# A change to a kernel

A Trainium2 kernel in raw Bass. Each change is traced through the code before it is run; then its result is given, and at the end why.

## The inputs

From the reference program:

~~~python
D_MODEL = 1024
BATCH = 1
SEQ = 256
DEPTH = 2
BRANCH_WIDTH = 512
N_BRANCHES = 3
HEAD_DIM = 64
NSA_HEADS = BRANCH_WIDTH // HEAD_DIM
NSA_KV_GROUPS = 2
NSA_GROUP = NSA_HEADS // NSA_KV_GROUPS
NSA_WIDTH = NSA_HEADS * HEAD_DIM
CMP_LEN = 32
CMP_STRIDE = 16
SLC_BLOCK = 64
SLC_TOPN = 16
WINDOW = 512
CMP_HIDDEN = 256
Q_BLOCK = 128
CONV_WIDTH = BRANCH_WIDTH
CONV_K = 3
RET_HEADS = 4
RET_HEAD_DIM = BRANCH_WIDTH // RET_HEADS
RET_WIDTH = RET_HEADS * RET_HEAD_DIM
RET_CHUNK = 128
ROPE_BASE = 10000.0
D_FF = 3584
N_EXPERTS = 8
TOP_K = 2
N_DENSE = (DEPTH + 1) // 2
N_MOE = DEPTH // 2
LN_EPS = 1e-5
ALPHA = (2.0 * DEPTH) ** 0.25
BETA = (8.0 * DEPTH) ** -0.25
SPLIT_SIZES = (NSA_WIDTH, 6 * NSA_KV_GROUPS * HEAD_DIM, 3 * NSA_HEADS,
               CONV_WIDTH, CONV_WIDTH, CONV_WIDTH,
               RET_WIDTH, RET_WIDTH, RET_WIDTH, RET_WIDTH,
               N_BRANCHES * D_MODEL)
IN_COLS = sum(SPLIT_SIZES)
_drawn_inputs = setup_inputs
def setup_inputs(seed: int = 0) -> dict:
    key = jax.random.key(seed)
    ks = jax.random.split(key, 24)
    f32 = jnp.float32
    def nrm(k, shape, scale):
        return jax.random.normal(k, shape, f32) * scale
    L = DEPTH
    return {
        "x": nrm(ks[0], (BATCH, SEQ, D_MODEL), 1.0),
        "w_in": nrm(ks[1], (L, D_MODEL, IN_COLS), D_MODEL ** -0.5),
        "cmp_pos": nrm(ks[2], (L, 2, CMP_LEN, HEAD_DIM), 0.1),
        "cmp_w1": nrm(ks[3], (L, 2, CMP_LEN * HEAD_DIM, CMP_HIDDEN), (CMP_LEN * HEAD_DIM) ** -0.5),
        "cmp_b1": nrm(ks[4], (L, 2, CMP_HIDDEN), 0.01),
        "cmp_w2": nrm(ks[5], (L, 2, CMP_HIDDEN, HEAD_DIM), CMP_HIDDEN ** -0.5),
        "cmp_b2": nrm(ks[6], (L, 2, HEAD_DIM), 0.01),
        "conv_w": nrm(ks[7], (L, CONV_K, CONV_WIDTH), CONV_K ** -0.5),
        "ret_gn_g": 1.0 + nrm(ks[8], (L, RET_WIDTH), 0.01),
        "ret_gn_b": nrm(ks[9], (L, RET_WIDTH), 0.01),
        "w_br": nrm(ks[10], (L, N_BRANCHES, BRANCH_WIDTH, D_MODEL), BETA * BRANCH_WIDTH ** -0.5),
        "w_out": nrm(ks[11], (L, D_MODEL, D_MODEL), BETA * D_MODEL ** -0.5),
        "ln1_g": 1.0 + nrm(ks[12], (L, D_MODEL), 0.01),
        "ln1_b": nrm(ks[13], (L, D_MODEL), 0.01),
        "ln2_g": 1.0 + nrm(ks[14], (L, D_MODEL), 0.01),
        "ln2_b": nrm(ks[15], (L, D_MODEL), 0.01),
        "ffn_gate": nrm(ks[16], (N_DENSE, D_MODEL, D_FF), D_MODEL ** -0.5),
        "ffn_up": nrm(ks[17], (N_DENSE, D_MODEL, D_FF), D_MODEL ** -0.5),
        "ffn_down": nrm(ks[18], (N_DENSE, D_FF, D_MODEL), BETA * D_FF ** -0.5),
        "moe_router": nrm(ks[19], (N_MOE, D_MODEL, N_EXPERTS), D_MODEL ** -0.5),
        "moe_gate": nrm(ks[20], (N_MOE, N_EXPERTS, D_MODEL, D_FF), D_MODEL ** -0.5),
        "moe_up": nrm(ks[21], (N_MOE, N_EXPERTS, D_MODEL, D_FF), D_MODEL ** -0.5),
        "moe_down": nrm(ks[22], (N_MOE, N_EXPERTS, D_FF, D_MODEL), BETA * D_FF ** -0.5),
    }
def setup_inputs(seed=0):
    import zlib
    import numpy as np
    out = dict(_drawn_inputs(seed))
    spreads = {}
    factors = {'cmp_pos': 8.0,
     'cmp_b1': 41.564,
     'cmp_b2': 37.054,
     'ret_gn_g': 34.754,
     'ret_gn_b': 33.178,
     'ln1_g': 2.925,
     'ln2_g': 3.163,
     'ln2_b': 2.989,
     'ln1_b': 4.248}
    for name, (base, spread) in spreads.items():
        noise = np.random.default_rng([zlib.crc32(name.encode()), seed]).standard_normal(out[name].shape)
        drawn = base * np.exp(spread * noise) if base else spread * noise
        out[name] = __import__('jax').numpy.asarray(drawn.astype(out[name].dtype))
    for name, factor in factors.items():
        out[name] = (out[name] * factor).astype(out[name].dtype)
    return out
~~~

## The kernel

This version passes the check below. Parts that the changes do not touch are left out, as marked.

~~~python
from contextlib import ExitStack
import numpy as np
import concourse.bass as bass
from concourse import mybir
F32 = mybir.dt.float32
F32R = mybir.dt.float32r
BF16 = mybir.dt.bfloat16
I32 = mybir.dt.int32
U32 = mybir.dt.uint32
ALU = mybir.AluOpType
ACT = mybir.ActivationFunctionType
AX_X = mybir.AxisListType.X
P = 128
D = 1024
T = 256
TT = T // P
L = 2
DK = D // P
WB = 512
DH = 64
# ... lines 21 to 25 left out
CH = 256
RH = 4
RD = WB // RH
FF = 3584
NB = FF // 512
NE = 8
NX = (2 * T) // (P + 1)
NI = NE + NX
# ... lines 34 to 37 left out
SUB = 2048
MIX = 46
FFN = 6 * NB
LAYER = MIX + FFN
MOE0 = LAYER + MIX
RING = 3
# ... lines 44 to 46 left out
SB = 2
TB = 4
YB = 6
MB = 7
ZM = 79
NORM_BANKS = (0, 1, 6, 7)
SCATTER = (MB, TB, TB + 1, YB)
# ... lines 54 to 70 left out
C_W = C_ONES + NC
# ... lines 72 to 87 left out
    def link(self, ins):
        self.mark(ins)
        self.wait()
def trunk(nc, wstream, x, consts, constb, small, ln, router, out):
    with ExitStack() as ctx:
# ... lines 93 to 97 left out
        w_hi = sb("w_hi", [P, RING, SUB], F32R)
        w_lo = sb("w_lo", [P, RING, SUB], F32R)
# ... lines 100 to 103 left out
        X = sb("X", [P, TT, D])
# ... lines 105 to 128 left out
        cst = sb("cst", [P, C_W])
# ... lines 130 to 136 left out
        route = sb("route", [P, 640])
        items = sb("items", [P, TT, NI + 1, 2])
        table = sb("table", [1, 16], I32)
# ... lines 140 to 142 left out
        PS = ctx.enter_context(nc.psum_tensor("PS", [P, 8, 512], F32))
# ... lines 144 to 147 left out
        iota = cst[:, C_IOTA:C_IOTA + P]
        iota8 = cst[:, C_IOTA8:C_IOTA8 + NE]
# ... lines 150 to 154 left out
        before = cb[:, B_LT:B_LT + P]
# ... lines 156 to 165 left out
        y_e = bufC[:, :, :].rearrange("p a t -> p (a t)")
        pick = rv[:, 0, 0:TT * P].rearrange("p (t s) -> p t s", t=TT)
        pickw = rv[:, 0, TT * P:2 * TT * P].rearrange("p (t s) -> p t s", t=TT)
        pickwT = rv[:, 1, 0:T]
        acc = merged[:, :, :].rearrange("p a t -> p (a t)").rearrange("p (t d) -> p t d", t=TT)
        xe_hi = xT_hi[:, :, 0:P]
        xe_lo = xT_lo[:, :, 0:P]
# ... lines 173 to 180 left out
        sub_used = sem("sub_used")
# ... lines 182 to 200 left out
        wr_hi_rdy, wr_rdy, log_ps, logT_rdy, log2_ps, cnt_in, cnt_ps, table_rdy = (
            sem(n) for n in ("wr_hi_rdy", "wr_rdy", "log_ps", "logT_rdy", "log2_ps", "cnt_in", "cnt_ps", "table_rdy"))
        router_exp, router_exped = sem("router_exp"), sem("router_exped")
        pick_rdy, pickw_rdy, gather_ps, xe_hi_rdy, xe_rdy, wt_ps, wt_rdy = (
            sem(n) for n in ("pick_rdy", "pickw_rdy", "gather_ps", "xe_hi_rdy", "xe_rdy", "wt_ps", "wt_rdy"))
        esilu_rdy, ehid_rdy, et_ps, ehT_hi, ehT_rdy, y_rdy, scat_ps, acc_rdy = (
            sem(n) for n in ("esilu_rdy", "ehid_rdy", "et_ps", "ehT_hi", "ehT_rdy", "y_rdy", "scat_ps", "acc_rdy"))
# ... lines 208 to 211 left out
        def raw_half(slot, half):
            return raw[:, slot, half * SUB:(half + 1) * SUB]
        block = ctx.enter_context(nc.Block())
        @block.sync
        def _(sp):
# ... lines 217 to 219 left out
            def tile(slot, src, index):
                sp.wait_ge(lo_done, 2 * index - 2 * RING + 2)
                sp.dma_start(raw[:, slot], src).then_inc(landed[slot], 16)
            with sp.Fori(0, rest // RING) as i:
                for c in range(RING):
                    t = i * RING + (RING + c)
                    tile(c, wstream[bass.ds(t, 1)].rearrange("a p c -> (a p) c"), t)
            for t in range(RING + rest // RING * RING, NTILES):
                tile(t % RING, wstream[t], t)
            sp.wait_ge(table_rdy, 1)
            extra = sp.value_load(table[0:1, NX:NX + 1], min_val=0, max_val=NX)
            with sp.If(extra > 0):
                with sp.Fori(0, extra) as i:
                    e = sp.value_load(table[0:1, bass.ds(i, 1)], min_val=0, max_val=NE - 1)
                    with sp.Fori(0, ITEM_TILES // RING) as b:
                        for c in range(RING):
                            t = e * ITEM_TILES + b * RING + (MOE0 // 2 + c)
                            tile((NTILES + c) % RING, wstream[bass.ds(t, 1)].rearrange("a p c -> (a p) c"),
                                 i * ITEM_TILES + b * RING + (NTILES + c))
            for c in range(2):
                tile((NTILES + c) % RING, wstream[c], extra * ITEM_TILES + (NTILES + c))
        @block.tensor
        def _(pe):
            mm = nc.tensor.matmul
            def sub_ready(s):
                pe.wait_ge(lo_done, s + 1)
            def fm_unit(bank, slot, chunks, rhs_hi, rhs_lo, nk, cols):
                for n, c in enumerate(chunks):
                    o = PS[:, bank, n * T:(n + 1) * T]
                    for k in range(nk):
                        at = slice(k * cols + c * P, k * cols + (c + 1) * P)
                        wh, wl = w_hi[:, slot, at], w_lo[:, slot, at]
                        mm(o, wh, rhs_hi[:, k, :], start=(k == 0), stop=False)
# ... lines 253 to 265 stand in the diff
                return last
            def to_features(n):
                for t in range(TT):
                    if n == 0:
                        pe.wait_ge(x_in, 16)
                    else:
                        pe.wait_ge(norm_rdy, TT * (n - 1) + t + 1)
                    for k in range(DK):
                        last = nc.tensor.transpose(PS[:, NORM_BANKS[2 * t + k // 4], (k % 4) * P:(k % 4 + 1) * P],
                                                   X[:, t, k * P:(k + 1) * P], ident)
                        if k % 4 == 3:
                            last.then_inc(norm_ps, 1)
            def mixer(l):
# ... lines 279 to 284 left out
                def proj(s, u):
                    sub_ready(base + s)
                    unit_free(u)
                    fm_unit(PA[u % 2], (base + s) % RING, (0,) if u == 5 else (0, 1), xT_hi, xT_lo, DK, 2 * P).then_inc(sub_used, 1)
                def compress(s):
# ... lines 290 to 293 left out
                    slot = (base + s) % RING
                    o = PS[0:ZM, YB, kv * CH:(kv + 1) * CH]
                    for j in range(8):
# ... lines 297 to 299 left out
                        wh, wl = (w[:, slot, j * CH:(j + 1) * CH] for w in (w_hi, w_lo))
                        mm(o, z(z_hi), wh, start=(jj == 0), stop=False)
                        mm(o, z(z_hi), wl, start=False, stop=False)
                        last = mm(o, z(z_lo), wh, start=False, stop=(jj == 15))
                    last.then_inc(sub_used, 1)
# ... lines 305 to 401 left out
                def ret_scores(h):
                    bank = SB + h % 2
# ... lines 404 to 408 left out
                    mm(PS[:, bank, T:T + P], rkT[:, h, P:T], rqT[:, h, P:T], start=True, stop=True).then_inc(rs_ps, 1)
                def ret_sums(h):
# ... lines 411 to 413 left out
                    b, cols = h % 2, slice(h * P, (h + 1) * P)
# ... lines 415 to 426 left out
                def branch(s, b):
# ... lines 428 to 433 left out
                    for n in range(2):
# ... lines 435 to 437 left out
                        last.then_inc(half_unit if n == 0 else sub_used, 1)
                def project_out(s):
# ... lines 440 to 443 left out
                    def lhs(k, t):
                        c = (k + 4) % DK
                        return act_hi[:, c, t * P:(t + 1) * P], act_lo[:, c, t * P:(t + 1) * P]
                    tm_block([(SB + half, 0, 0), (TB + half, 1, 0)], (base + s) % RING, lhs,
                             range(4 * kh, 4 * kh + 4), 512, kh == 0, kh == 1).then_inc(sub_used, 1)
# ... lines 449 to 494 left out
            def dense():
                f0 = MIX
                def up(b, s, which, first=False):
                    banks = (0, 1) if which == "gate" else (6, 7)
                    for n in range(2):
                        sub_ready(s + n)
                        if not first:
                            pe.wait_ge(silu_rdy if which == "gate" else hid_ff, b * 2 + (n - 1))
                        fm_unit(banks[n], (static[0] + n) % RING, (0, 1), xT_hi, xT_lo, DK,
                                2 * P).then_inc(sub_used, 1)
                    static[0] += 2
                def down(b, s, first, final):
                    for n in range(2):
                        sub_ready(s + n)
                        pe.wait_ge(hT_rdy, 2 * b + n + 1)
                        def lhs(k, t):
                            return act_hi[:, k, t * P:(t + 1) * P], act_lo[:, k, t * P:(t + 1) * P]
                        tm_block([(SB + 2 * t + c, t, 512 * c) for t in range(TT) for c in range(2)],
                                 (static[0] + n) % RING, lhs, (2 * n, 2 * n + 1), 1024, first and n == 0,
                                 final and n == 1).then_inc(sub_used, 1)
# ... lines 515 to 521 left out
                with pe.Fori(1, NB - 1) as b:
# ... lines 523 to 526 left out
                b = NB - 1
                up(b, f0 + 2 + 6 * b, "up")
                down(b, f0 + 4 + 6 * b, False, True)
            def router_logits():
                pe.wait_ge(xT_rdy, TT * 2 * 4)
                pe.wait_ge(wr_rdy, 1)
                for k in range(DK):
                    mm(PS[:, 0, 0:T], wr_hi[:, k, :], xT_hi[:, k, :], start=(k == 0), stop=False)
                    mm(PS[:, 0, 0:T], wr_hi[:, k, :], xT_lo[:, k, :], start=False, stop=False)
                    last = mm(PS[:, 0, 0:T], wr_lo[:, k, :], xT_hi[:, k, :], start=False, stop=(k == DK - 1))
                last.then_inc(log_ps, 1)
                pe.wait_ge(logT_rdy, 1)
                for t in range(TT):
                    last = nc.tensor.transpose(PS[:, 1, t * NE:(t + 1) * NE], logT[:, t * P:(t + 1) * P],
                                               ident[0:NE, 0:NE])
                last.then_inc(log2_ps, 1)
                pe.wait_ge(cnt_in, 1)
                m = [chosen_b[:, t, :] for t in range(TT)]
                mm(PS[:, 0, 0:NE], before, m[0], start=True, stop=True)
                mm(PS[:, 0, NE:2 * NE], before, m[1], start=True, stop=False)
# ... lines 547 to 572 stand in the diff
                        last = nc.tensor.transpose(PS[:, YB, c * P:(c + 1) * P], hidden_e[:, c * P:(c + 1) * P], ident)
                    last.then_inc(et_ps, 1)
                def up(s, at):
                    for h in range(2):
                        up_half(s + h, at + h, 1, h)
                def down(n, s, at, first, final):
                    pe.wait_ge(ehT_rdy, n + 1)
                    for h in range(2):
                        sub_ready(s + h)
                        tm_block([(SB + c, 0, 512 * c) for c in range(2)], (at + h) % RING, lhs_h,
                                 (2 * h, 2 * h + 1), 1024, first and h == 0, final and h == 1).then_inc(sub_used, 1)
# ... lines 584 to 600 stand in the diff
                    body(i * NB, s0 + 2, MOE0 + 2, True)
                    with pe.Fori(1, NB - 1) as b:
# ... lines 603 to 617 stand in the diff
            mixer(0)
            to_features(1)
            dense()
            to_features(2)
            mixer(1)
            to_features(3)
            router_logits()
            experts()
        @block.scalar
        def _(act):
            activate = nc.scalar.activation
            chain = Chain(act, act_chain)
            def split(at, k=0):
                if at % 2 == 0:
                    act.wait_ge(landed[at // 2 % RING], (k + (at // 6 + 1)) * 16)
                if at >= RING:
                    act.wait_ge(sub_used, k * 6 + (at - RING + 1))
                activate(w_hi[:, at % RING], raw_half(at // 2 % RING, at % 2), ACT.Copy).then_inc(hi_done, 1)
            def norm(n):
                if n:
                    act.wait_ge(var_rdy, n)
                    activate(rstd[:, 0:TT], mv[:, 0:TT, 1], ACT.Sqrt, bias=eps[:, :]).then_inc(std_rdy, 1)
                if n < 4:
                    for b in range(4):
                        act.wait_ge(norm_ps, 4 * n + b + 1)
                        t, c = divmod(b, 2)
                        activate(xT_hi[:, 4 * c:4 * c + 4, t * P:(t + 1) * P],
                                 PS[:, NORM_BANKS[b], :].rearrange("p (k t) -> p k t", k=4),
                                 ACT.Copy).then_inc(xT_hi_rdy, 1)
            def load_norm(n):
                act.dma_start(lnp[:, :, :], ln[n - 1].partition_broadcast(P)).then_inc(lnp_in, 16)
            def mixer(l):
# ... lines 650 to 652 left out
                def after(s):
# ... lines 654 to 657 left out
                    act.wait_ge(sub_used, base + s + 1)
                    if s < 2:
                        activate(qT[:, 2 * s:2 * s + 2], pa(s), ACT.Copy).then_inc(act_free, 1)
                    elif s == 2:
                        for kv in range(2):
                            activate(zg_hi[:, 3 * kv + 2, :], sm[:, l, S_POS + kv * P:S_POS + (kv + 1) * P], ACT.Copy)
# ... lines 664 to 668 left out
                    elif s == 3:
# ... lines 670 to 673 left out
                        activate(vT[:, 0, :], pa(3)[:, 1, :], ACT.Copy).then_inc(act_free, 1)
                    elif s == 9:
                        activate(ngT[:, :], pa(5)[0:3 * NH, 0, :], ACT.Tanh, scale=0.5).then_inc(act_free, 1)
                    elif s == 7:
                        activate(hid[0:ZM, :], PS[0:ZM, YB, :], ACT.Copy).then_inc(hid_rdy, 1)
                    elif s in (10, 11):
                        c = 2 * (s - 10)
                        activate(bufA[:, c:c + 2], pa(s), ACT.Copy).then_inc(act_free, 1)
                    elif s == 15:
                        act.wait_ge(dve_free, unit_count(NU - 1, "dve") * l + unit_count(U_CONV_B + 1, "dve"))
                        activate(act_hi[:, 0:4], bufC[:, :, :], ACT.Copy).then_inc(yB_hi, 1)
                    elif s in (20, 21):
                        c = 2 * (s - 20)
                        act.wait_ge(yB_lo, l + 1)
                        activate(rvT[:, c:c + 2], pa(s), ACT.Copy).then_inc(act_free, 1)
                    elif s in (22, 23):
                        c = 2 * (s - 22)
                        activate(rg[:, c:c + 2], pa(s), ACT.Copy).then_inc(act_free, 1)
                    else:
# ... lines 693 to 702 left out
                        activate(G[:, c:c + 2], pa(u), ACT.Tanh, scale=0.5).then_inc(act_free, 1)
                def merged_hi(half):
                    for n in range(2):
# ... lines 706 to 708 left out
                        activate(act_hi[:, s:s + 2], merged[:, c:c + 2], ACT.Copy, scale=0.5).then_inc(m_hi, 1)
                def exps(j):
                    kind, qt, g, a = STEPS[j]
                    act.wait_ge(max_rdy, NS * l + j + 1)
                    if kind == "cmp":
                        activate(cprob[:, :, :], cprob[:, :, :], ACT.Exp, scale=DH ** -0.5).then_inc(exp_rdy, 1)
# ... lines 715 to 722 left out
                def drain_transposes(j):
                    kind, qt, g, a = STEPS[j]
                    act.wait_ge(pt_ps, NS * l + j + 1)
                    if kind == "cmp":
                        activate(cprobT[0:NC, 0:512], PS[0:NC, TB, :], ACT.Copy).then_inc(ptA_rdy, 1)
                    else:
                        activate(probT[:, 0:512], PS[:, TB, :], ACT.Copy).then_inc(ptA_rdy, 1)
                def drain_group(j):
                    kind, qt, g, a = STEPS[j]
                    act.wait_ge(av_ps, 8 * l + sum(s[0] == "full" for s in STEPS[:j + 1]))
                    activate(act_hi[:, 4 + 2 * g:6 + 2 * g, qt * P:(qt + 1) * P],
                             PS[:, YB, 0:2 * P].rearrange("p (c t) -> p c t", c=2), ACT.Copy).then_inc(yA_hi, 1)
# ... lines 735 to 742 left out
                for s in range(MIX):
# ... lines 744 to 747 left out
                    if s == 10:
                        act.wait_ge(vt_ps, l + 1)
                        activate(V[:, :, :, :].rearrange("p a t c -> p (a t c)"), PS[:, MB, :], ACT.Copy)
                        activate(gate[:, :, :].rearrange("p t c -> p (t c)"), PS[:, TB, 0:TT * 24], ACT.Copy,
                                 bias=0.5, scale=0.5).then_inc(v_rdy, 1)
# ... lines 753 to 761 left out
                    if s in (22, 24):
                        t = (s - 22) // 2
                        act.wait_ge(rvt_ps, TT * l + t + 1)
                        activate(rv[:, t, :], PS[:, MB, :], ACT.Copy).then_inc(rv_rdy, 1)
                    if s == RET0:
                        load_norm(2 * l + 1)
                    if s == RET0 + 1:
                        act.wait_ge(rs_ps, RH * (l + 1))
                        activate(rkT, rg[:, :, :], ACT.Tanh, scale=0.5).then_inc(tanh_rdy, 1)
                        act.wait_ge(gvar_rdy, l + 1)
                        activate(rstd[:, 0:8], mv[:, 0:8, 1], ACT.Sqrt, bias=eps[:, :]).then_inc(gstd_rdy, 1)
                    if s == RET0 + 2:
                        act.wait_ge(yC_rdy, l + 1)
                        activate(act_hi[:, 0:4], bufC[:, :, :], ACT.Copy).then_inc(yC_hi, 1)
            def dense():
                f0 = MIX
                def silu_half(b, s, n, first=False):
                    act.wait_ge(sub_used, s + 1)
                    if not first:
                        act.wait_ge(hid_ff, b * 2 + (n - 1))
                    activate(silu[:, 2 * n:2 * n + 2], PS[:, n, :].rearrange("p (c t) -> p c t", c=2),
                             ACT.Silu).then_inc(silu_rdy, 1)
                def hidden_half(b, n):
                    act.wait_ge(hid_ff, b * 2 + (n + 1))
                    activate(act_hi[:, 2 * n:2 * n + 2], hidden[:, 2 * n:2 * n + 2], ACT.Copy).then_inc(hT_hi_rdy, 1)
                def body(b, k, at):
                    for c in range(6):
                        if c < 2:
                            hidden_half(b, c)
                        elif c < 4:
                            silu_half(b + 1, k * 6 + (at + c), c - 2)
                        split(at + c + RING, k)
                for n in range(2):
                    silu_half(0, f0 + n, n, True)
                    split(f0 + n + RING)
                body(0, 0, f0 + 2)
                with act.Fori(1, NB - 1) as b:
                    body(b, b - 1, f0 + 8)
                for c in range(4):
                    if c < 2:
# ... lines 802 to 809 stand in the diff
                        activate(xe_hi[:, 4 * c:4 * c + 4, :], PS[:, TB + c, :].rearrange("p (k t) -> p k t", k=4),
                                 ACT.Copy).then_inc(xe_hi_rdy, 1)
                def silu_block(n, s):
                    act.wait_ge(sub_used, s + 1)
                    activate(silu_e, PS[:, 0, :], ACT.Silu).then_inc(esilu_rdy, 1)
                def hidden_block(n):
                    act.wait_ge(et_ps, n + 1)
# ... lines 817 to 832 stand in the diff
                    with act.Fori(1, NB - 1) as b:
                        body(i * NB + b, i * NB + b, s0 + b * 6 + 2)
# ... lines 835 to 842 stand in the diff
                    activate(y_e, PS[:, SB:SB + 2, :].rearrange("p a c -> p (a c)"), ACT.Copy).then_inc(y_rdy, 1)
            act.dma_start(X[:, :, :], x.rearrange("(t p) d -> p t d", p=P)).then_inc(x_in, 16)
            act.dma_start(cst[:, :], consts).then_inc(const_in, 16)
            act.dma_start(cstf, constb).then_inc(const_in, 16)
            act.dma_start(sm[:, :, :], small.rearrange("l p c -> p l c")).then_inc(const_in, 16)
            for s in range(RING):
                split(s)
            act.wait_ge(const_rdy, 1)
            norm(0)
            mixer(0)
            norm(1)
            act.wait_ge(norm_rdy, TT)
            load_norm(2)
# ... lines 856 to 863 left out
            activate(wr_hi, wr, ACT.Copy).then_inc(wr_hi_rdy, 1)
            act.wait_ge(log_ps, 1)
            activate(logT, PS[0:NE, 0, 0:T], ACT.Copy).then_inc(logT_rdy, 1)
            act.wait_ge(router_exp, 1)
            activate(route[:, 96:98], route[:, 98:100], ACT.Exp).then_inc(router_exped, 1)
# ... lines 869 to 875 left out
        def _(dve):
            v = nc.vector
            chain = Chain(dve, dve_chain)
            def split(at, k=0):
                dve.wait_ge(hi_done, k * 6 + (at + 1))
                v.tensor_tensor(w_lo[:, at % RING], raw_half(at // 2 % RING, at % 2), w_hi[:, at % RING],
                                ALU.subtract).then_inc(lo_done, 1)
            def norm(n):
                if n:
                    if n < 4:
                        dve.wait_ge(sub_used, (MIX, LAYER, MOE0)[n - 1])
# ... lines 887 to 904 left out
                    for t in range(TT):
                        chain.link(v.scalar_tensor_tensor(X[:, t, :], src[:, t, :], mv[:, t, 0:1], lnp[:, 0, :],
                                                          ALU.subtract, ALU.mult))
                        v.scalar_tensor_tensor(X[:, t, :], X[:, t, :], rstd[:, t:t + 1], lnp[:, 1, :], ALU.mult,
                                               ALU.add).then_inc(norm_rdy, 1)
                if n < 4:
                    for b in range(4):
# ... lines 912 to 914 left out
                        v.tensor_tensor(xT_lo[at], PS[:, NORM_BANKS[b], :].rearrange("p (k t) -> p k t", k=4),
                                        xT_hi[at], ALU.subtract).then_inc(xT_rdy, 1)
            def mixer(l):
# ... lines 918 to 929 left out
                def rotary(dst, u):
# ... lines 931 to 934 left out
                    v.tensor_tensor(tmp[64:128], pa(u)[0:64], sin[0:64], ALU.mult).then_inc(dve_free, 1)
                    dve.wait_ge(dve_free, unit_count(NU - 1, "dve") * l + unit_count(u, "dve"))
                    v.tensor_tensor(dst, dst, tmp[:, :, :], ALU.add).then_inc(rot_rdy, 1)
                def gated(u, b, c):
                    g = G[:, c % 4:c % 4 + 2]
                    if b == FIRST_BRANCH:
                        v.scalar_tensor_tensor(merged[:, c:c + 2], g, 1.0, pa(u), ALU.add,
                                               ALU.mult).then_inc(dve_free, 1)
                        return
                    v.scalar_tensor_tensor(tmp[:, :, :], g, 1.0, pa(u), ALU.add, ALU.mult).then_inc(dve_free, 1)
                    dve.wait_ge(dve_free, unit_count(NU - 1, "dve") * l + unit_count(u, "dve"))
                    o = merged[:, c:c + 2]
                    if b == LAST_BRANCH:
                        v.tensor_tensor(o, o, tmp[:, :, :], ALU.add).then_inc(m_rdy, 1)
# ... lines 949 to 951 left out
                def after(s):
                    dve.wait_ge(lo_done, base + s + RING)
                    if s in (2, 8, 12, 13, 14, 15, 16, 17, 18, 19):
                        dve.wait_ge(sub_used, base + s + 1)
# ... lines 956 to 971 left out
                    elif s in (12, 13):
                        c = 2 * (s - 12)
                        dve.wait_ge(act_free, unit_count(NU - 1, "act") * l + unit_count(U_CONV_C + s - 12, "act"))
                        v.tensor_tensor(bufB[:, c:c + 2, 2:T + 2], pa(s - 4), bufA[:, c:c + 2],
                                        ALU.mult).then_inc(dve_free, 1)
# ... lines 977 to 980 left out
                    elif s in (14, 15):
# ... lines 982 to 984 left out
                        if s == 15:
                            dve.wait_ge(yB_hi, l + 1)
                            v.tensor_tensor(act_lo[:, 0:4], bufC[:, :, :], act_hi[:, 0:4],
                                            ALU.subtract).then_inc(yB_lo, 1)
# ... lines 989 to 992 left out
                    elif BRANCH0 <= s < OUT0:
# ... lines 994 to 997 left out
                        for m in range(2):
# ... lines 999 to 1001 left out
                            else:
                                dve.wait_ge(sub_used, base + s + 1)
                            dve.wait_ge(act_free, unit_count(NU - 1, "act") * l + unit_count(u - 2, "act"))
                            gated(u, b, 4 * half + 2 * m)
                        if b == LAST_BRANCH:
                            for m in range(2):
# ... lines 1008 to 1010 left out
                                v.scalar_tensor_tensor(act_lo[:, q:q + 2], merged[:, c:c + 2], 0.5,
                                                       act_hi[:, q:q + 2], ALU.mult, ALU.subtract).then_inc(m_lo, 1)
                def maxima(j):
                    kind, qt, g, a = STEPS[j]
                    dve.wait_ge(s_ps, NS * l + j + 1)
                    if kind == "cmp":
# ... lines 1017 to 1020 left out
                        v.tensor_tensor(cprob[:, :, :].rearrange("p (b i) n -> p b i n", b=2), s,
                                        top.unsqueeze(3).broadcast_to([P, 2, NH // 2, NC]),
                                        ALU.subtract).then_inc(max_rdy, 1)
# ... lines 1024 to 1027 left out
                    v.tensor_scalar(stat[:, 8:8 + NR], stat[:, 0:NR], -DH ** -0.5, None,
                                    ALU.mult).then_inc(max_rdy, 1)
                def normalise(j):
# ... lines 1031 to 1035 left out
                    if kind == "cmp":
# ... lines 1037 to 1044 left out
                        v.tensor_tensor(cprob[:, :, :], cprob[:, :, :],
                                        stat[:, 40:40 + NH].unsqueeze(2).broadcast_to([P, NH, NC]),
                                        ALU.mult).then_inc(prob_rdy, 1)
# ... lines 1048 to 1053 left out
                    v.tensor_tensor(prob[:, :, 0:w], prob[:, :, 0:w],
                                    stat[:, 40:40 + NR].unsqueeze(2).broadcast_to([P, NR, w]),
                                    ALU.mult).then_inc(prob_rdy, 1)
                def drain_transposes(j):
# ... lines 1058 to 1061 left out
                    if kind == "cmp":
                        v.tensor_copy(cprobT[0:NC, 512:1024], PS[0:NC, TB + 1, :]).then_inc(ptD_rdy, 1)
                    else:
                        v.tensor_copy(probT[:, 512:1024], PS[:, TB + 1, :]).then_inc(ptD_rdy, 1)
                def drain_group(j):
# ... lines 1067 to 1069 left out
                    v.tensor_tensor(act_lo[at], PS[:, YB, 0:2 * P].rearrange("p (c t) -> p c t", c=2), act_hi[at],
                                    ALU.subtract).then_inc(yA_lo, 1)
                def decayed(h):
# ... lines 1073 to 1077 left out
                    v.tensor_tensor(inn[:, b, T:T + P], PS[:, SB + b, T:T + P], decay[:, h, 0:P],
                                    ALU.mult).then_inc(inn_rdy, 1)
# ... lines 1080 to 1094 left out
                def retained():
# ... lines 1096 to 1103 left out
                    v.scalar_tensor_tensor(bufC[:, :, :], bufC[:, :, :], 0.5, rkT, ALU.mult,
                                           ALU.mult).then_inc(yC_rdy, 1)
                    dve.wait_ge(yC_hi, l + 1)
                    v.tensor_tensor(act_lo[:, 0:4], bufC[:, :, :], act_hi[:, 0:4], ALU.subtract).then_inc(yC_lo, 1)
# ... lines 1108 to 1143 left out
            def dense():
                f0 = MIX
                def hidden_half(b, s, n):
                    dve.wait_ge(sub_used, s + 1)
                    dve.wait_ge(silu_rdy, b * 2 + (n + 1))
                    v.tensor_tensor(hidden[:, 2 * n:2 * n + 2], PS[:, 6 + n, :].rearrange("p (c t) -> p c t", c=2),
                                    silu[:, 2 * n:2 * n + 2], ALU.mult).then_inc(hid_ff, 1)
                    dve.wait_ge(hT_hi_rdy, b * 2 + (n + 1))
                    v.tensor_tensor(act_lo[:, 2 * n:2 * n + 2], hidden[:, 2 * n:2 * n + 2], act_hi[:, 2 * n:2 * n + 2],
                                    ALU.subtract).then_inc(hT_rdy, 1)
# ... lines 1154 to 1161 left out
                with dve.Fori(1, NB - 1) as b:
                    body(b, b - 1, f0 + 8)
                for c in range(4):
                    if c < 2:
                        hidden_half(NB - 1, f0 + FFN - 4 + c, c)
                    split(f0 + FFN - 4 + c + RING)
            def routing():
                def at(a, n, k):
                    return route[:, a:a + n * k].rearrange("p (n k) -> p n k", n=n)
                lg, mx, ix, m1, m2, ch = (at(16 * n, TT, NE) for n in range(6))
                link = chain.link
                dve.wait_ge(wr_hi_rdy, 1)
                v.tensor_tensor(wr_lo, wr, wr_hi, ALU.subtract).then_inc(wr_rdy, 1)
                v.tensor_scalar(acc, X[:, :, :], ALPHA, None, ALU.mult).then_inc(acc_rdy, 1)
                link(v.memset(items[:, :, NI, :], -1.0))
                dve.wait_ge(log2_ps, 1)
                link(v.tensor_copy(lg, PS[:, 1, 0:TT * NE].rearrange("p (n k) -> p n k", n=TT)))
# ... lines 1179 to 1185 left out
                io = iota8.unsqueeze(1).broadcast_to([P, TT, NE])
                def wide(a):
                    return a.broadcast_to([P, TT, NE])
                v.tensor_tensor(m1, io, wide(ix[:, :, 0:1]), ALU.is_equal)
                link(v.tensor_tensor(m2, io, wide(ix[:, :, 1:2]), ALU.is_equal))
                v.tensor_tensor(chosen_b[:, :, :], m1, m2, ALU.add).then_inc(cnt_in, 1)
                v.tensor_tensor(ch, m1, m2, ALU.add)
                v.tensor_tensor(route[:, 98:100], mx[:, :, 1], mx[:, :, 0], ALU.subtract).then_inc(router_exp, 1)
                dve.wait_ge(router_exped, 1)
                e, s, p1, p2 = (route[:, a:a + 2] for a in (96, 100, 102, 104))
                link(v.tensor_scalar(s, e, 1.0, None, ALU.add))
                link(v.reciprocal(p1, s))
                link(v.tensor_tensor(p2, e, p1, ALU.mult))
                w1, w2 = at(112, TT, NE), at(128, TT, NE)
                v.tensor_tensor(w1, m1, wide(p1.unsqueeze(2)), ALU.mult)
                link(v.tensor_tensor(w2, m2, wide(p2.unsqueeze(2)), ALU.mult))
                pos, wgt = items[:, :, 0:NE, 0], items[:, :, 0:NE, 1]
                v.tensor_tensor(wgt, w1, w2, ALU.add)
                dve.wait_ge(cnt_ps, 1)
                po = at(144, TT, NE)
# ... lines 1206 to 1247 stand in the diff
                    v.tensor_tensor(hidden_e, PS[:, 1, :], silu_e, ALU.mult).then_inc(ehid_rdy, 1)
                def lower(n):
                    dve.wait_ge(ehT_hi, n + 1)
                    v.tensor_tensor(hT_lo, PS[:, YB, :], hT_hi, ALU.subtract).then_inc(ehT_rdy, 1)
                def body(n, k, s):
# ... lines 1253 to 1263 stand in the diff
                        last = v.tensor_scalar(pickw[:, t, :], iota, items[:, t, bass.ds(i, 1), 0],
                                               items[:, t, bass.ds(i, 1), 1], ALU.is_equal, ALU.mult)
                    last.then_inc(pickw_rdy, 1)
                    dve.wait_ge(gather_ps, i * 2 + 2)
# ... lines 1268 to 1273 stand in the diff
                    k = i * NB + (NB - 1)
# ... lines 1275 to 1292 stand in the diff
            v.tensor_copy(cb[:, :], cstf).then_inc(const_rdy, 1)
            for s in range(RING):
                split(s)
            norm(0)
            mixer(0)
            norm(1)
            dense()
            norm(2)
            mixer(1)
            norm(3)
            routing()
            experts()
            norm(4)
def host_layout(a):
# ... lines 1307 to 1313 left out
    for l in range(L):
        w = a["w_in"][l]
        q, kv, ng, rest = w[:, :512], w[:, 512:1280], w[:, 1280:1304], w[:, 1304:]
        ngp = np.zeros((D, 256), np.float32)
        ngp[:, :24] = ng
        conv_b, conv_c, conv_h = rest[:, :512], rest[:, 512:1024], rest[:, 1024:1536]
        ret, mg = rest[:, 1536:3584], rest[:, 3584:].reshape(D, 3, D)
        first = list(cut(np.concatenate([q, kv, ngp], 1), DK))
        subs += first[:4]
        for kv_ in range(2):
            w1 = a["cmp_w1"][l, kv_].reshape(16, P, CH)
            for h in range(2):
                subs.append(w1[8 * h:8 * h + 8].transpose(1, 0, 2).reshape(P, SUB))
        subs += first[4:]
        subs += list(cut(np.concatenate([conv_c, conv_h, conv_b, ret], 1), DK))
        for b in (1, 0, 2):
            g = cut(mg[:, b], DK)
            br = [rows(a["w_br"][l, b][:, c * 512:(c + 1) * 512], 4).reshape(P, SUB) for c in range(2)]
            subs += [g[0], g[1], br[0], g[2], g[3], br[1]]
        for c in range(2):
            wo = rows(a["w_out"][l][:, c * 512:(c + 1) * 512], DK)
# ... lines 1335 to 1367 left out
    for l in range(L):
# ... lines 1369 to 1372 left out
        w2 = a["cmp_w2"][l].reshape(2, 2, P, DH)
# ... lines 1374 to 1394 left out
        at = C_DEC + 256 * h
# ... lines 1396 to 1430 left out
~~~

## The check

Each version is built for the chip and then run in the instruction-level simulator with its race detector on. The run must end, and the outputs must be finite and agree with the reference within bounds. A version can fail by a data race, a semaphore race, a deadlock, NaN or inf, wrong values, a read of memory that it has not written, or a refusal by the build. The simulator fills memory that was never written with NaN and refuses most reads of bytes that still belong to an earlier tile.

## Change 1, to the kernel above

~~~diff
--- before.py
+++ after.py
@@ -253,13 +253,13 @@
                         mm(o, wh, rhs_lo[:, k, :], start=False, stop=False)
                         last = mm(o, wl, rhs_hi[:, k, :], start=False, stop=(k == nk - 1))
                 return last
-            def tm_block(outs, slot, lhs, ks, cols, first, final):
+            def tm_block(outs, slot, lhs, ks, cols, first, final, at=0):
                 for bank, tok, c0 in outs:
                     o = PS[:, bank, :]
                     for n, k in enumerate(ks):
                         lh, ll = lhs(k, tok)
-                        wh = w_hi[:, slot, n * cols + c0:n * cols + c0 + 512]
-                        wl = w_lo[:, slot, n * cols + c0:n * cols + c0 + 512]
+                        w0 = (at + n) * cols + c0
+                        wh, wl = w_hi[:, slot, w0:w0 + 512], w_lo[:, slot, w0:w0 + 512]
                         mm(o, lh, wh, start=(first and n == 0), stop=False)
                         mm(o, lh, wl, start=False, stop=False)
                         last = mm(o, ll, wh, start=False, stop=(final and n == len(ks) - 1))
@@ -547,26 +547,31 @@
                 mm(PS[:, 0, NE:2 * NE], ones, m[0], start=False, stop=True)
                 mm(PS[:, 0, 2 * NE:3 * NE], ones, m[0], start=True, stop=False)
                 mm(PS[:, 0, 2 * NE:3 * NE], ones, m[1], start=False, stop=True).then_inc(cnt_ps, 1)
-            def gather(i):
-                pe.wait_ge(pick_rdy, i + 1)
-                for k in range(DK):
+            def gather(i, ks=range(DK)):
+                if ks[0] == 0:
+                    pe.wait_ge(pick_rdy, i + 1)
+                for k in ks:
                     for t in range(TT):
                         last = mm(PS[:, TB + k // 4, (k % 4) * P:(k % 4 + 1) * P], X[:, t, k * P:(k + 1) * P],
                                   pick[:, t, :], start=(t == 0), stop=(t == TT - 1))
                     if k % 4 == 3:
                         last.then_inc(gather_ps, 1)
             def experts():
+                gather(0)
                 pe.wait_ge(table_rdy, 1)
                 n_items = pe.value_load(table[0:1, NX + 1:NX + 2], min_val=NE, max_val=NI)
-                gather(0)
                 def lhs_x(k, t):
                     return xe_hi[:, k, :], xe_lo[:, k, :]
                 def lhs_h(k, t):
                     return hT_hi[:, k * P:(k + 1) * P], hT_lo[:, k * P:(k + 1) * P]
-                def up_half(s, at, bank, n):
+                def up_half(s, at, bank, n, middle=None):
                     sub_ready(s)
-                    tm_block([(bank, 0, 0)], at % RING, lhs_x, range(4 * n, 4 * n + 4), 512, n == 0,
-                             n == 1).then_inc(sub_used, 1)
+                    for m in range(2):
+                        last = tm_block([(bank, 0, 0)], at % RING, lhs_x, range(4 * n + 2 * m, 4 * n + 2 * m + 2), 512,
+                                        n == 0 and m == 0, n == 1 and m == 1, at=2 * m)
+                        if m == 0 and middle:
+                            middle()
+                    last.then_inc(sub_used, 1)
                 def hidden_transposes(n):
                     pe.wait_ge(ehid_rdy, n + 1)
                     for c in range(4):
@@ -584,17 +589,24 @@
                 def body(n, s, at, first=False):
                     up(s, at)
                     pe.wait_ge(esilu_rdy, n + 1)
-                    up_half(s + 2, at + 2, 0, 0)
-                    hidden_transposes(n)
+                    up_half(s + 2, at + 2, 0, 0, lambda: hidden_transposes(n))
                     up_half(s + 3, at + 3, 0, 1)
                     down(n, s + 4, at + 4, first, False)
+                def scatter(i):
+                    pe.wait_ge(wt_rdy, i + 1)
+                    pe.wait_ge(y_rdy, i + 1)
+                    for n in range(4):
+                        t, c = divmod(n, 2)
+                        mm(PS[:, SCATTER[n], :], pickwT[:, t * P:(t + 1) * P],
+                           y_e[:, c * 512:(c + 1) * 512], start=True, stop=True).then_inc(scat_ps, 1)
                 with pe.Fori(0, n_items) as i:
                     s0 = i * FFN + MOE0
                     pe.wait_ge(xe_rdy, i * 2 + 2)
                     up_half(s0, MOE0, 0, 0)
                     up_half(s0 + 1, MOE0 + 1, 0, 1)
+                    scatter(i)
                     pe.wait_ge(pickw_rdy, i + 1)
-                    pe.wait_ge(acc_rdy, i * 4 + 1)
+                    pe.wait_ge(acc_rdy, i * 4 + 2)
                     for t in range(TT):
                         last = nc.tensor.transpose(PS[:, MB, t * P:(t + 1) * P], pickw[:, t, :], ident)
                     last.then_inc(wt_ps, 1)
@@ -603,15 +615,12 @@
                         body(i * NB + b, s0 + b * 6 + 2, MOE0 + 2)
                     n = i * NB + (NB - 1)
                     up(s0 + (FFN - 4), MOE0 + 2)
-                    gather(i + 1)
+                    gather(i + 1, range(DK // 2))
                     hidden_transposes(n)
+                    gather(i + 1, range(DK // 2, DK))
                     down(n, s0 + (FFN - 2), MOE0 + 4, False, True)
-                    pe.wait_ge(wt_rdy, i + 1)
-                    pe.wait_ge(y_rdy, i + 1)
-                    for n in range(4):
-                        t, c = divmod(n, 2)
-                        mm(PS[:, SCATTER[n], :], pickwT[:, t * P:(t + 1) * P],
-                           y_e[:, c * 512:(c + 1) * 512], start=True, stop=True).then_inc(scat_ps, 1)
+                pe.wait_ge(xe_rdy, n_items * 2 + 2)
+                scatter(n_items)
             pe.wait_ge(const_in, 16 * 3)
             pe.wait_ge(const_rdy, 2)
             to_features(0)
@@ -802,8 +811,6 @@
                         hidden_half(NB - 1, c)
                     split(f0 + FFN - 4 + c + RING)
             def experts():
-                act.wait_ge(table_rdy, 1)
-                n_items = act.value_load(table[0:1, NX + 1:NX + 2], min_val=NE, max_val=NI)
                 def gather(i):
                     for c in range(2):
                         act.wait_ge(gather_ps, i * 2 + (c + 1))
@@ -817,16 +824,21 @@
                     activate(hT_hi, PS[:, YB, :], ACT.Copy).then_inc(ehT_hi, 1)
                 def body(n, k, s):
                     for c in range(6):
+                        if c == 2:
+                            hidden_block(n)
+                        split(MOE0 + 2 + c + RING, k)
                         if c == 3:
-                            hidden_block(n)
                             silu_block(n + 1, s + c)
-                        split(MOE0 + 2 + c + RING, k)
+                activate(y_e, cst[:, 0:D], ACT.Copy, scale=0.0).then_inc(y_rdy, 1)
                 gather(0)
+                act.wait_ge(table_rdy, 1)
+                n_items = act.value_load(table[0:1, NX + 1:NX + 2], min_val=NE, max_val=NI)
+                activate(pickwT, cst[:, 0:T], ACT.Copy, scale=0.0).then_inc(wt_rdy, 1)
                 with act.Fori(0, n_items) as i:
                     s0 = i * FFN + MOE0
                     split(MOE0 + RING, i * NB)
+                    split(MOE0 + 1 + RING, i * NB)
                     silu_block(i * NB, s0 + 1)
-                    split(MOE0 + 1 + RING, i * NB)
                     act.wait_ge(wt_ps, i + 1)
                     activate(pickwT, PS[:, MB, 0:T], ACT.Copy).then_inc(wt_rdy, 1)
                     body(i * NB, i * NB, s0 + 2)
@@ -835,8 +847,8 @@
                     k = i * NB + (NB - 1)
                     split(MOE0 + 2 + RING, k)
                     split(MOE0 + 3 + RING, k)
+                    hidden_block(k)
                     gather(i + 1)
-                    hidden_block(k)
                     split(MOE0 + 4 + RING, k)
                     split(MOE0 + 5 + RING, k)
                     act.wait_ge(sub_used, s0 + FFN)
@@ -1206,42 +1218,51 @@
                 link(v.scalar_tensor_tensor(po, PS[:, 0, 0:TT * NE].rearrange("p (n k) -> p n k", n=TT), 1.0, ch,
                                             ALU.add, ALU.mult))
                 link(v.tensor_scalar(pos, po, -1.0, None, ALU.add))
-                over, rank, sel, pr = route[:, 160:168], route[:, 168:176], route[:, 176:184], at(192, NE, NE)
+                picks(0)
+                over, rank, pr = route[:, 160:168], route[:, 168:176], at(192, NE, NE)
+                sel, named = at(256, NX, NE), at(256 + NX * NE, NX, NE)
                 link(v.tensor_scalar(over, PS[:, 0, 2 * NE:3 * NE], float(P), None, ALU.is_gt))
                 link(v.tensor_tensor(pr, tri8, over.unsqueeze(1).broadcast_to([P, NE, NE]), ALU.mult))
-                link(v.reduce_sum(rank, pr, AX_X))
+                v.reduce_sum(rank, pr, AX_X)
                 count = route[:, 184:185]
                 link(v.reduce_sum(count, over, AX_X))
-                past = at(256, TT, NE)
-                link(v.tensor_scalar(past, pos, float(1 - P), None, ALU.add))
-                for j in range(NX):
-                    r = route[:, 272 + 16 * j:288 + 16 * j]
-                    link(v.scalar_tensor_tensor(sel, rank, float(j), over, ALU.is_equal, ALU.mult))
-                    s2 = sel.unsqueeze(1).broadcast_to([P, TT, NE])
-                    link(v.tensor_tensor(r[:, 8:16], sel, iota8, ALU.mult))
-                    link(v.reduce_sum(r[:, 0:1], r[:, 8:16], AX_X))
-                    link(v.tensor_tensor(w1, past, s2, ALU.mult))
-                    link(v.reduce_sum(r[:, 2:4], w1, AX_X))
-                    v.tensor_scalar(items[:, :, NE + j, 0], r[:, 2:4], -1.0, None, ALU.add)
-                    link(v.tensor_tensor(w2, wgt, s2, ALU.mult))
-                    link(v.reduce_sum(r[:, 4:6], w2, AX_X))
-                    v.tensor_copy(items[:, :, NE + j, 1], r[:, 4:6])
-                    link(v.tensor_copy(table[0:1, j:j + 1], r[0:1, 0:1]))
+                past = at(144, TT, NE)
+                v.tensor_scalar(past, pos, float(1 - P), None, ALU.add)
+                link(v.tensor_tensor(sel, rank.unsqueeze(1).broadcast_to([P, NX, NE]),
+                                     iota8[:, 0:NX].unsqueeze(2).broadcast_to([P, NX, NE]), ALU.is_equal))
+                link(v.tensor_tensor(sel, sel, over.unsqueeze(1).broadcast_to([P, NX, NE]), ALU.mult))
+                chosen = [at(320 + TT * NX * NE * n, TT * NX, NE).rearrange("p (t j) e -> p t j e", t=TT)
+                          for n in range(2)]
+                v.tensor_tensor(named, sel, iota8.unsqueeze(1).broadcast_to([P, NX, NE]), ALU.mult)
+                for t in range(TT):
+                    for n, of in enumerate((past, wgt)):
+                        last = v.tensor_tensor(chosen[n][:, t], sel, of[:, t, :].unsqueeze(1).broadcast_to([P, NX, NE]),
+                                               ALU.mult)
+                link(last)
+                number = route[:, 186:186 + NX]
+                v.reduce_sum(number, named, AX_X)
+                for t in range(TT):
+                    v.reduce_sum(items[:, t, NE:NI, 0], chosen[0][:, t], AX_X)
+                    last = v.reduce_sum(items[:, t, NE:NI, 1], chosen[1][:, t], AX_X)
+                link(last)
+                v.tensor_scalar(items[:, :, NE:NI, 0], items[:, :, NE:NI, 0], -1.0, None, ALU.add)
+                v.tensor_copy(table[0:1, 0:NX], number[0:1, :])
                 v.tensor_copy(table[0:1, NX:NX + 1], count[0:1, :])
                 v.tensor_scalar(table[0:1, NX + 1:NX + 2], count[0:1, :], float(NE), None,
                                 ALU.add).then_inc(table_rdy, 1)
                 dve.wait_ge(table_rdy, 1)
+                gather(0)
+            def picks(i):
+                for t in range(TT):
+                    last = v.tensor_scalar(pick[:, t, :], iota, items[:, t, bass.ds(i, 1), 0], None, ALU.is_equal)
+                last.then_inc(pick_rdy, 1)
+            def gather(i):
+                for c in range(2):
+                    dve.wait_ge(xe_hi_rdy, i * 2 + (c + 1))
+                    v.tensor_tensor(xe_lo[:, 4 * c:4 * c + 4, :], PS[:, TB + c, :].rearrange("p (k t) -> p k t", k=4),
+                                    xe_hi[:, 4 * c:4 * c + 4, :], ALU.subtract).then_inc(xe_rdy, 1)
             def experts():
                 n_items = dve.value_load(table[0:1, NX + 1:NX + 2], min_val=NE, max_val=NI)
-                def picks(i):
-                    for t in range(TT):
-                        last = v.tensor_scalar(pick[:, t, :], iota, items[:, t, bass.ds(i, 1), 0], None, ALU.is_equal)
-                    last.then_inc(pick_rdy, 1)
-                def gather(i):
-                    for c in range(2):
-                        dve.wait_ge(xe_hi_rdy, i * 2 + (c + 1))
-                        v.tensor_tensor(xe_lo[:, 4 * c:4 * c + 4, :], PS[:, TB + c, :].rearrange("p (k t) -> p k t", k=4),
-                                        xe_hi[:, 4 * c:4 * c + 4, :], ALU.subtract).then_inc(xe_rdy, 1)
                 def hidden_block(n, s):
                     dve.wait_ge(sub_used, s + 1)
                     dve.wait_ge(esilu_rdy, n + 1)
@@ -1253,11 +1274,17 @@
                     for c in range(6):
                         if c == 1:
                             hidden_block(n, s + 1)
-                        if c == 3:
+                        if c == 2:
                             lower(n)
                         split(MOE0 + 2 + c + RING, k)
-                picks(0)
-                gather(0)
+                def add_scattered(i):
+                    for n in range(4):
+                        t, c = divmod(n, 2)
+                        dve.wait_ge(scat_ps, i * 4 + (n + 1))
+                        o = acc[:, t, c * 512:(c + 1) * 512]
+                        if n == 0:
+                            dve.wait_ge(acc_rdy, i * 4 + 1)
+                        v.tensor_tensor(o, o, PS[:, SCATTER[n], :], ALU.add).then_inc(acc_rdy, 1)
                 with dve.Fori(0, n_items) as i:
                     s0 = i * FFN + MOE0
                     for t in range(TT):
@@ -1268,6 +1295,7 @@
                     picks(i + 1)
                     split(MOE0 + RING, i * NB)
                     split(MOE0 + 1 + RING, i * NB)
+                    add_scattered(i)
                     body(i * NB, i * NB, s0 + 2)
                     with dve.Fori(1, NB - 1) as b:
                         body(i * NB + b, i * NB + b, s0 + b * 6 + 2)
@@ -1275,18 +1303,12 @@
                     split(MOE0 + 2 + RING, k)
                     hidden_block(k, s0 + (FFN - 3))
                     split(MOE0 + 3 + RING, k)
+                    lower(k)
                     gather(i + 1)
-                    lower(k)
                     split(MOE0 + 4 + RING, k)
                     split(MOE0 + 5 + RING, k)
-                    for n in range(4):
-                        t, c = divmod(n, 2)
-                        dve.wait_ge(scat_ps, i * 4 + (n + 1))
-                        o = acc[:, t, c * 512:(c + 1) * 512]
-                        if n == 0:
-                            dve.wait_ge(acc_rdy, i * 4 + 1)
-                        v.tensor_tensor(o, o, PS[:, SCATTER[n], :], ALU.add).then_inc(acc_rdy, 1)
-                dve.wait_ge(acc_rdy, n_items * 4 + 1)
+                add_scattered(n_items)
+                dve.wait_ge(acc_rdy, n_items * 4 + 5)
             v.memset(bufB[:, :, 0:2], 0.0)
             v.memset(eps[:, :], EPS).then_inc(const_rdy, 1)
             dve.wait_ge(const_in, 48)
~~~

### Trace

1. The diff, in order.
   - `tm_block` gains `at`, an offset in the weight slot.
   - PE `gather` takes `ks`. `gather(0)` moves ahead of the `table_rdy` wait.
   - `up_half` runs as two `tm_block` calls with an optional `middle`. `hidden_transposes` (bank YB=6) runs inside it.
   - `scatter(i)` (banks 7, 4, 5, 6) moves to the top of the next item, plus one after the loop. The wait before the `pickw` transposes becomes `acc_rdy >= i*4+2`.
   - Scalar: `y_e` and `pickwT` are zeroed with increments. `hidden_block`, `silu_block`, `split` and `gather` are reordered.
   - Vector: `picks(0)` and `gather(0)` move into `routing`. The overflow loop becomes wide operations over `route`. `lower` comes earlier, and `add_scattered` moves.

2. `up_half` columns. With `cols=512`, m=0 has `at=0` and w0 = 0, 512; m=1 has `at=2` and w0 = 1024, 1536. The k values for n=1 are 4,5 then 6,7. The old call used offsets 0..3 for k = 4n..4n+3, so the pairing is equal. Start is set only at n=0, m=0, first k; stop only at the end. Bank 0's accumulation is split by transposes into bank 6, whose zero region is bank 6 alone. The sum survives.

3. Does `middle` inside sub s+2 deadlock? `hidden_transposes(n)` waits `ehid_rdy n+1`. Vector reaches `hidden_block(n, s+1)` at c=1 after the c=0 split, and needs `sub_used s+2` and `esilu_rdy n+1`; both precede sub s+2. Scalar splits c=0 and c=1 need `sub_used` s+1 and s+2, then c=2 needs `et_ps n+1`, which comes from the middle. Sub s+3 needs split c=0 and s+4 needs split c=1; Vector does c=1 right after `hidden_block`, before `lower(n)`. Scalar's c=3 split needs s+4, and `silu_block` at c=3 waits for the same value. No cycle.

4. Buffer reuse in the body. `hT_hi` is rewritten at c=2 after `et_ps n+1`, which follows `down(n-1)` on PE, where matmuls complete in order. `silu_e` is rewritten at c=3 after `et_ps n+1`, which follows `ehid_rdy n+1`, the increment of its reader. Bank 0 is rewritten after `esilu_rdy n+1`, and bank 1 after `ehid_rdy`. All closed.

5. Scatter counts. Zeroing gives `y_rdy`=1 and `wt_rdy`=1. Item 0: `scatter(0)` waits 1 and 1, and multiplies zeros. The transposes then give `wt_ps`=1, and Scalar makes `wt_rdy`=2; item end makes `y_rdy`=2. Item 1 waits 2 and 2, reading item 0's y and weights. After the loop, n_items+1 of each is exactly reached. `acc_rdy` starts at 1 from `acc = X*ALPHA`; item i adds 4 from i*4+1. The final value is 4*n_items+5, matching the wait before `norm(4)`.

6. Can bank 7 be overwritten before it is added? `SCATTER[0]` is MB, and the transposes into MB wait `acc_rdy >= i*4+2`, which is exactly the n=0 add of this item. Before that, `scatter(i)` writes MB after `wt_rdy >= i+1`, Scalar's last read of it. `pickwT` is rewritten after `wt_ps i+1`, behind the scatter matmuls on PE.

7. Banks 4 and 5: `scatter(i)` follows `xe_rdy >= i*2+2`, so both the Scalar and Vector reads of gather i are done. The next writer is `gather(i+1)`, whose `pick_rdy i+2` comes from a `picks` placed before the adds, so that wait alone would not order it. PE however has passed `hidden_transposes` for earlier blocks, whose `ehid_rdy` Vector issues after `add_scattered(i)`; the Vector queue is FIFO. The same wait covers bank 6 before its first transpose. The last scatter is guarded by `xe_rdy >= n_items*2+2`, the count after gathers 0..n_items. Bank 6's earlier readers end in `ehT_rdy`, waited by `down`.

8. Banks 2,3 and y. The removed end-of-item `y_rdy` wait also kept the next `down` off SB. Now `scatter(i)` waits `y_rdy >= i+1` before item i's first `down`. `y_e` is rewritten after `sub_used >= s0+FFN`, later than `scatter(i)` on PE.

9. Item tail. PE: up, gather k=0..3, transposes, gather k=4..7, down. Scalar: two splits, `hidden_block(k)`, `gather(i+1)`. Vector: split, hidden, split, `lower(k)`, gather. Only `ehid_rdy` gates the middle, and `gather_ps` rises at k=3 and k=7. xe is last read by the final `up`, before the gather on PE. At the item top, Vector needs `hi_done` for two splits, Scalar needs `sub_used` s0+1, s0+2, and PE supplies both before `scatter(i)`. No cycle.

10. Start-up. `picks(0)` reads `items[:, :, 0, 0]`, written by the linked `pos` op. PE `gather(0)` needs only `pick_rdy` 1 and X. Scalar writes `xe_hi`, part of `xT_hi`, after `gather_ps`, behind the router matmuls and Vector's `norm(3)` reads. Bank 0's `over` read precedes `table_rdy`, which PE awaits before writing bank 0. `picks` and the Vector `gather` are defined at the engine function's level before `routing()` is called. Scalar reads `table` after its own wait.

11. Zero sources. `cst[:, 0:D]` fits, since `C_DEC` alone has 1024 columns, and its DMA is awaited through `const_rdy`. Both outputs have a legal Scalar form already used for these tiles. `y_e` is `bufC`; its Vector readers ended before `router_exp`, which Scalar awaited. Aliases of `bufC` in left-out lines cannot be checked.

12. Wide routing. NX = 512//129 = 3 and NI = 11. `sel` is 256..279, `named` 280..303, `chosen` 320..367 and 368..415, `number` 186..188, `count` 184, all disjoint within 640. `past` reuses 144..159 after `po`'s last reader was linked. `rank` is unlinked, but the linked `count` reduction follows it in FIFO order. `named` and `past` are likewise covered by `link(last)` and the `sel` links. A member at pos 130 gives past = 3, minus 1 = 2 = pos-128; an unselected row sums to 0 and becomes -1. `number` gives the expert index, as before. The final -1 op on items precedes the `table_rdy` wait that Vector itself makes before `pickw`.

13. Weighing. The riskiest new access is the scatter into banks 4 to 7 at the item top, closed by `xe_rdy >= i*2+2`, `acc_rdy >= i*4+2` and the later `ehid_rdy`. Counts match at first, middle and last item. The remaining doubt is only aliasing in left-out lines. The forecast is a pass.

Verdict before the run: it passes the check (chance of passing: 88 in 100).

### Result

The version passed the check.

## Why change 1 passed

A near version failed with a data race:

~~~text
PsumBankConflict: PSUM bank conflict (core 0): PE WRITE(PS) and the earlier DVE READ(PS) both use PSUM bank 4, partitions 0-31, and nothing orders them: the earlier instruction is DVE instruction #1157 and engine PE is only synchronized with DVE instructions through #1156.
Prior Instruction I-8692 : DVE TensorTensor wait:S[xe_hi_rdy]>=R[DVE_tmp_8689] out=[dt.float32r@xT_lo_set:[[2048, 128], [256, 4], [1, 128]]] in=[dt.float32@PS_set+2048:[[4096, 128], [1, 512]], dt.float32r@xT_hi_set:[[2048, 128], [256, 4], [1, 128]]] op=AluOpType.subtract  update:S[xe_rdy]++1
[cut]
~~~

From that version to this one:

~~~diff
--- before.py
+++ after.py
@@ -620,4 +620,5 @@
                     gather(i + 1, range(DK // 2, DK))
                     down(n, s0 + (FFN - 2), MOE0 + 4, False, True)
+                pe.wait_ge(xe_rdy, n_items * 2 + 2)
                 scatter(n_items)
             pe.wait_ge(const_in, 16 * 3)
~~~

The weakest point is the scatter after the loop. `scatter(i)` writes banks 7, 4, 5 and 6. On the last trip `gather(i + 1)` still fills banks 4 and 5, and Vector's `gather` reads them for `xe_lo`.

Inside the loop, the next item's `pe.wait_ge(xe_rdy, i * 2 + 2)` orders those reads before the scatter. After the last trip no next item exists. `pe.wait_ge(xe_rdy, n_items * 2 + 2)` takes over. Two increments for each of gathers 0 to n_items make exactly that count.

The near version lacks only this line. Its message names PE's write to bank 4 against DVE I-8692, the subtract that follows `xe_hi_rdy` and increments `xe_rdy`. PE was synchronized only through #1156, likely the `lower(k)` now placed just before `gather(i + 1)`, since `down` waits on `ehT_rdy`. The `y_rdy` wait covers Scalar's bank reads but not Vector's. The rule, from the message and the PSUM page, is that two engines on one bank and quadrant must be ordered.

The other moved reuse also holds: `acc_rdy >= i*4+2` makes the first add finish before the transposes overwrite bank 7.

On a chip. No chip run of this version is shown, and a pass in the simulator leaves that open.

The trace in hindsight. The forecast was right. Step 7 decided it and names the exact line and count that separate the two versions.

Step 9 is false in "Only `ehid_rdy` gates the middle": the first half of the gather also runs `pe.wait_ge(pick_rdy, i + 1)` with i+1 passed, so it needs `pick_rdy` at i+2. `picks(i + 1)` at the item top supplies it, so no deadlock follows.

Step 11 is false in "its DMA is awaited through `const_rdy`": Scalar waits only for 1, which the `eps` memset gives before `dve.wait_ge(const_in, 48)`. The order comes through PE's `const_in` wait and the later `norm_ps` waits.

Step 11 left aliases of `bufC` in unprinted lines open; the pass settles that for the simulator.

To carry over. When a consumer is moved from the end of a loop body to the top of the next trip, list the waits that the loop top gives it and check that the copy after the loop has each one, here the Vector drain of the shared PSUM banks.
